# A change to a kernel

A Trainium2 kernel in raw Bass. Each change is traced through the code before it is run; then its result is given, and at the end why.

## The inputs

From the reference program:

~~~python
D_MODEL = 1024
BATCH = 1
SEQ = 128
DEPTH = 1
DEC_BATCH = 1
DEC_SEQ = 256
PAST_LEN = 128
GRID_W = 64
POOL_WIDTH = 512
POOL_GROUPS = 4
POOL_GROUP_DIM = POOL_WIDTH // POOL_GROUPS
POOL_WINDOWS = (2, 4, 8, 16)
MLSTM_HEADS = 4
MLSTM_HEAD_DIM = 128
MLSTM_WIDTH = MLSTM_HEADS * MLSTM_HEAD_DIM
MIX_WIDTH = POOL_WIDTH + MLSTM_WIDTH
N_DIR = 2
GATE_COLS = N_DIR * 2 * MLSTM_HEADS
IN_COLS = POOL_WIDTH + 4 * MLSTM_WIDTH + GATE_COLS
CHUNK = 64
N_EXPERTS = 64
TOP_K = 6
N_EXPERT_GROUPS = 8
TOPK_GROUPS = 4
EXPERT_DIM = 256
SHARED_DIM = 256
ROUTED_SCALE = 2.5
N_MOD = 6
EPS = 1e-6
kernel_name = "hybrid_pool_mlstm_moe_flow_step"
_drawn_inputs = setup_inputs
def setup_inputs(seed: int = 0) -> dict:
    key = jax.random.key(seed)
    ks = jax.random.split(key, 26)
    D = D_MODEL
    H, Dh = MLSTM_HEADS, MLSTM_HEAD_DIM
    def nrm(k, shape, s):
        return jax.random.normal(k, shape, jnp.float32) * s
    def gain(k):
        return 1.0 + nrm(k, (DEPTH, D), 0.05)
    b_i = nrm(ks[0], (DEPTH, N_DIR, 1, H), 0.1)
    b_f = 3.0 + 3.0 * jax.random.uniform(ks[1], (DEPTH, N_DIR, 1, H), jnp.float32)
    return {
        "x_prompt": nrm(ks[2], (BATCH, SEQ, D), 1.0),
        "x_sample": nrm(ks[3], (DEC_BATCH, DEC_SEQ, D), 1.0),
        "state_C": nrm(ks[4], (DEC_BATCH, DEPTH, N_DIR, H, Dh, Dh), 0.3),
        "state_n": nrm(ks[5], (DEC_BATCH, DEPTH, N_DIR, H, Dh), 0.3),
        "state_m": nrm(ks[6], (DEC_BATCH, DEPTH, N_DIR, H), 1.0),
        "c": nrm(ks[7], (DEC_BATCH, D), 1.0),
        "c_ctx": nrm(ks[8], (D,), 1.0),
        "w_ada": nrm(ks[9], (DEPTH, D, N_MOD * D), 0.5 * D ** -0.5),
        "b_ada": nrm(ks[10], (DEPTH, N_MOD * D), 0.1),
        "g_pre_mix": gain(ks[11]),
        "w_in": nrm(ks[12], (DEPTH, D, IN_COLS), D ** -0.5),
        "b_gate": jnp.concatenate([b_i, b_f], axis=2),
        "w_pool": nrm(ks[13], (DEPTH, POOL_GROUPS, POOL_GROUP_DIM, POOL_GROUP_DIM), POOL_GROUP_DIM ** -0.5),
        "pool_scale": 1.0 + nrm(ks[14], (DEPTH, POOL_WIDTH), 0.1),
        "w_out": nrm(ks[15], (DEPTH, MIX_WIDTH, D), MIX_WIDTH ** -0.5),
        "g_post_mix": gain(ks[16]),
        "g_pre_ffn": gain(ks[17]),
        "w_router": nrm(ks[18], (DEPTH, D, N_EXPERTS), D ** -0.5),
        "b_router": nrm(ks[19], (DEPTH, N_EXPERTS), 0.01),
        "w_expert_gu": nrm(ks[20], (DEPTH, N_EXPERTS, D, 2 * EXPERT_DIM), D ** -0.5),
        "w_expert_down": nrm(ks[21], (DEPTH, N_EXPERTS, EXPERT_DIM, D), EXPERT_DIM ** -0.5),
        "w_shared_gu": nrm(ks[22], (DEPTH, D, 2 * SHARED_DIM), D ** -0.5),
        "w_shared_down": nrm(ks[23], (DEPTH, SHARED_DIM, D), SHARED_DIM ** -0.5),
        "g_post_ffn": gain(ks[24]),
    }
def setup_inputs(seed=0):
    import zlib
    import numpy as np
    out = dict(_drawn_inputs(seed))
    spreads = {}
    factors = {'g_post_ffn': 4.048}
    for name, (base, spread) in spreads.items():
        noise = np.random.default_rng([zlib.crc32(name.encode()), seed]).standard_normal(out[name].shape)
        drawn = base * np.exp(spread * noise) if base else spread * noise
        out[name] = __import__('jax').numpy.asarray(drawn.astype(out[name].dtype))
    for name, factor in factors.items():
        out[name] = (out[name] * factor).astype(out[name].dtype)
    return out
~~~

## The kernel

This version passes the check below. Parts that the changes do not touch are left out, as marked.

~~~python
from contextlib import ExitStack
import numpy as np
import concourse.bass as bass
from concourse import mybir
P = 128
D = 1024
NC = D // P
T_CTX, T_LAT = 128, 256
T = T_CTX + T_LAT
NT = T // P
GRID_W = 64
WINDOWS = (2, 4, 8, 16)
H = 4
DH = 128
DV = DH + 1
MW = H * DH
# ... lines 17 to 32 left out
FIXED = 5
# ... lines 34 to 93 left out
LOADS = [RANK_OF[n] for n in range(NE)]
# ... lines 95 to 120 left out
C_IDENT = 0
# ... lines 122 to 157 left out
class Chain:
    def __init__(self, engine, semaphore, count=0):
        self.engine, self.semaphore, self.count = engine, semaphore, count
    def add(self, instruction):
        instruction.then_inc(self.semaphore, 1)
        self.count = self.count + 1
    def wait(self):
        self.engine.wait_ge(self.semaphore, self.count)
    def link(self, instruction):
        self.add(instruction)
        self.wait()
def build_layer(nc, t_in, t_out):
    with ExitStack() as ctx:
        cursor = [(nc.sbuf_base + 31) // 32 * 32]
        def at(name, shape, offset, dt=F32):
            return nc.alloc_sbuf_tensor_at(name, shape, dt, offset=offset)
# ... lines 174 to 183 left out
        def sem(name):
            return ctx.enter_context(nc.semaphore(name))
# ... lines 186 to 202 left out
        hT = place("hT", [P, NC, T])
        w_hi = [at(f"w_hi{k}", [P, NC // 2, MW], tail[k], F32R) for k in range(2)]
        tT_hi = [at(f"tT_hi{k}", [P, NC // 2, T], tail[2 + k], F32R) for k in range(2)]
# ... lines 206 to 211 left out
        modrow = place("modrow", [P, 12, P])
# ... lines 213 to 217 left out
        grow = place("grow", [P, 3, 2, P])
# ... lines 219 to 229 left out
        BC = region(24576)
        Z = region(49152)
# ... lines 232 to 234 left out
        ident = const[:, C_IDENT:C_IDENT + P]
# ... lines 236 to 243 left out
        g_lf = at("g_lf", [36, T], BC + 1536)
        g_t = at("g_t", [36, T], BC + 3072)
        g_b = at("g_b", [36, T], BC + 4608)
# ... lines 247 to 253 stand in the diff
        kw = [at("kw0", [P, DH], BC + 10816), at("kw1", [P, DH], BC + 11328)]
        wg_hi = at("wg_hi", [P, NC, P], BC + 12288, F32R)
        wg_lo = at("wg_lo", [P, NC, P], BC + 16384, F32R)
# ... lines 257 to 263 stand in the diff
        hgT = at("hgT", [P, NC * BATCH, P], BC)
        hgT_over = at("hgT_over", [P, NC, P], BC)
        act_s = at("act_s", [P, 2, P], BC + 16384)
# ... lines 267 to 277 left out
        kT = at("kT", [P, H, T], Z + 18432)
        v1 = at("v1", [P, NT, H, DV], Z + 24576)
        k_tok = at("k_tok", [P, MW], Z + 30784)
        poolm = at("poolm", [P, len(WINDOWS), T_CTX + 2 * T_LAT], Z + 32832)
        c0n = at("c0n", [P, 2 * H, DV], Z + 43072)
        gT = at("gT", [P, 3, NT, 2 * H], Z + 47200)
# ... lines 284 to 290 stand in the diff
                   8: at("ada_acc8", [P, 2, 512], BC + 6144), 9: at("ada_acc9", [P, 2, 512], BC + 10240)}
        h_hi = at("h_hi", [P, NT, NC, P], Z, F32R)
        h_lo = at("h_lo", [P, NT, NC, P], Z + 12288, F32R)
# ... lines 294 to 320 left out
        pool_scale = small[:, 18:22]
        ct = small[:, 22:38].rearrange("p (m c) -> p m c", m=2)
        eps = small[:, 38:39]
        sum_sq2 = small[:, 40:43]
        rstd2 = small[:, 43:46]
        psum = ctx.enter_context(nc.psum_tensor("psum", [P, 8 * 512], F32))
        def bank(b, a=0, z=512):
            return psum[:, 512 * b + a:512 * b + z]
        x_in, ct_in, const_in = sem("x_in"), sem("ct_in"), sem("const_in")
        rows_in, gate_in, pool_in = sem("rows_in"), sem("gate_in"), sem("pool_in")
        state_in, router_in, grow2_in = sem("state_in"), sem("router_in"), sem("grow2_in")
# ... lines 332 to 337 left out
        out_sem, m_out = sem("out_sem"), sem("m_out")
        dve_own, act_own = sem("dve_own"), sem("act_own")
        q_in, sel_ready, ada_part, ada_summed = sem("q_in"), sem("sel_ready"), sem("ada_part"), sem("ada_summed")
        zeroed, sc_ready, sq_ready, xn_ready = sem("zeroed"), sem("sc_ready"), sem("sq_ready"), sem("xn_ready")
        mod_ready, modT_done, modT_ready = sem("mod_ready"), sem("modT_done"), sem("modT_ready")
        mod_a_ready, h1_act, h1_dve = sem("mod_a_ready"), sem("h1_act"), sem("h1_dve")
        wgp_ready, gates_done, z_done, z_act, z_dve = (
            sem("wgp_ready"), sem("gates_done"), sem("z_done"), sem("z_act"), sem("z_dve"))
        abs_ready, soft_ready, scans_ready, w_ready, nat_ready = (
            sem("abs_ready"), sem("soft_ready"), sem("scans_ready"), sem("w_ready"), sem("nat_ready"))
        gT_done, gT_ready, em_ready, ktok_done, ktok_ready = (
            sem("gT_done"), sem("gT_ready"), sem("em_ready"), sem("ktok_done"), sem("ktok_ready"))
        w_lo_last = sem("w_lo_last")
        w_hi_ready, w_lo_ready, half_used = sem("w_hi_ready"), sem("w_lo_ready"), sem("half_used")
        th_ready, tl_ready, mhi_ready = sem("th_ready"), sem("tl_ready"), sem("mhi_ready")
# ... lines 353 to 359 stand in the diff
        yml_ready, mT_done, mT_ready, mods_out, mods_final = (
            sem("yml_ready"), sem("mT_done"), sem("mT_ready"), sem("mods_out"), sem("mods_final"))
# ... lines 362 to 388 left out
        def rows_to_dram(engine, m, first, end, semaphore):
            engine.dma_start(mod_dram[m, first:end, :].rearrange("i (j x) -> j i x", j=4), modrow[m:m + 97:32, first:end, :])\
                .then_inc(semaphore, 16)
        def row_from_dram(engine, dst, m, first, semaphore):
# ... lines 393 to 452 left out
        def low(engine, k):
            w, half = SPLIT[k]
            s = chunk[w] % PSLOTS
            cs = slice(4 * half, 4 * half + 4)
            engine.wait_ge(w_hi_ready, k + 1)
            engine.tensor_tensor(w_lo[s][:, cs, :], w_gu[s][:, cs, :], w_hi[half][:, :, :].bitcast(F32), ALU.subtract)\
                .then_inc(w_lo_ready, 1)
        LAST_HALF = SPLIT.index(("w1", 1))
        LAST_CUT = 6
        def last_low(engine, first, end, semaphore):
            s = chunk["w1"] % PSLOTS
            engine.wait_ge(w_hi_ready, LAST_HALF + 1)
            engine.tensor_tensor(w_lo[s][:, first:end, :], w_gu[s][:, first:end, :],
                                 w_hi[1][:, first - 4:end - 4, :].bitcast(F32), ALU.subtract).then_inc(semaphore, 1)
        def three(t, out, lhs, rhs, start, stop):
            t.matmul(out, lhs[0], rhs[0], start=start, stop=False)
            t.matmul(out, lhs[0], rhs[1], start=False, stop=False)
# ... lines 470 to 475 stand in the diff
            first = T_CTX - 1 if tile == 0 else T - 1 - P * (tile - 1)
            last = first - P
            return slice(first, last if last >= 0 else None, -1)
# ... lines 479 to 543 left out
        def _(sp):
            for i in range(NT):
                src = t_in["x_prompt"][0] if i == 0 else t_in["x_sample"][0, P * (i - 1):P * i, :]
                sp.dma_start(x[:, i, :], src).then_inc(x_in, 16)
            def constants_of_mixer():
                sp.dma_start(poolm[:, :, :].rearrange("p g n -> p (g n)"), t_in["pool_constants"]).then_inc(pool_in, 16)
                sp.dma_start(w_pool[:, :, :], t_in["w_pool"][0].rearrange("g c e -> c g e")).then_inc(pool_in, 16)
                sp.dma_start(c0n[:, :, 0:DH], t_in["state_C"][0, 0].rearrange("d h k v -> k (d h) v")).then_inc(state_in, 16)
                with nc.allow_non_contiguous_dma(reason="a few hundred single values"):
                    sp.dma_start(pool_scale, t_in["pool_scale"][0].rearrange("(g e) -> e g", e=P)).then_inc(pool_in, 16)
                    sp.dma_start(c0n[:, :, DH:DV].rearrange("p r o -> p (r o)"),
                                t_in["state_n"][0, 0].rearrange("d h k -> k (d h)")).then_inc(state_in, 16)
# ... lines 556 to 589 left out
            for k in range(GROUPS):
# ... lines 591 to 595 left out
                for half, h in enumerate(HALF):
                    for n, e in chosen_e.items():
# ... lines 598 to 611 left out
                        src = w_egu[e:e + 1, :, h, :] if LOADS[n] < FIXED else w_egu[bass.ds(e, 1), :, h, :]
# ... lines 613 to 671 left out
            for i in range(NT - 1):
                sp.wait_ge(y_out, i + 1)
                dst = t_out[0][0] if i == 0 else t_out[1][0, P * (i - 1):P * i, :]
                sp.dma_start(dst, x[:, i, :]).then_inc(out_sem, 16)
# ... lines 676 to 680 left out
            sp.wait_ge(m_out, 32)
        @block.scalar
        def _(a):
            own = Chain(a, act_own)
            a.wait_ge(zeroed, 1)
            for m, name in enumerate(("c_ctx", "c")):
                src = (t_in["c_ctx"] if m == 0 else t_in["c"][0]).rearrange("(p c) -> p c", c=NC)
                a.dma_start(ct[:, m, :], src).then_inc(ct_in, 16)
# ... lines 689 to 695 left out
            a.activation(sum_sq, sum_sq, ACT.Sqrt, bias=eps, scale=1.0 / D).then_inc(sq_ready, 1)
# ... lines 697 to 707 left out
            def shifted(c):
                for m, (lo, hi) in enumerate(((0, T_CTX), (T_CTX, T))):
                    a.activation(hT[:, c, lo:hi], psum[:, T * c + lo:T * c + hi], ACT.Identity,
                                 bias=modT[:, 0, c, m:m + 1], scale=modT[:, 1, c, m:m + 1]).then_inc(h1_act, 1)
            def high_tokens(first, end):
# ... lines 713 to 716 left out
                a.activation(tT_hi[first // 4][:, first % 4:end - 4 * (first // 4), :], hT[:, first:end, :], ACT.Copy)\
                    .then_inc(th_ready, 1)
# ... lines 719 to 727 left out
            def z_evac(n):
                w, i = z_units[n]
                wait_unit(a, n)
                if w == "q":
                    a.activation(qT[:, i, :], bank(z_bank(n), 0, T), ACT.Copy).then_inc(z_act, 1)
                elif w == "k":
                    a.activation(kT[:, i, :], bank(z_bank(n), 0, T), ACT.Copy, scale=DH ** -0.5).then_inc(z_act, 1)
                elif w == "u":
                    a.activation(u_tok[:, i, :], bank(z_bank(n)), ACT.Copy).then_inc(z_act, 1)
                else:
                    a.activation(o_tok[:, i, :], bank(z_bank(n)), ACT.Sigmoid).then_inc(z_act, 1)
# ... lines 739 to 742 left out
            a.wait_ge(abs_ready, 1)
            own.link(a.activation(g_t[:, :], g_t[:, :], ACT.Exp, scale=-1.0))
# ... lines 745 to 750 left out
            a.activation(g_t[:, 0:T_CTX], g_u[:, 0:T_CTX], ACT.Exp, bias=g_lf[:, T_CTX - 1:T_CTX]).then_inc(w_ready, 1)
            a.activation(g_t[:, T_CTX:T], g_lf[:, T_CTX:T], ACT.Exp, bias=m0).then_inc(w_ready, 1)
            for d in range(2):
                a.dma_start(t_out[4][0, 0, d].rearrange("(h o) -> h o", o=1),
                            g_b[32 * d:32 * d + H, T_CTX - 1:T_CTX]).then_inc(m_out, 16)
            a.wait_ge(mod_a_ready, 2)
            for m in range(2):
                a.dma_start(grow[m:m + 97:32, 0, :, :], t_in["g_post_ffn"][0].rearrange("(i j x) -> j i x", i=2, j=4))\
                    .then_inc(grow2_in, 16)
            high(6)
            high(7)
            a.wait_ge(gT_ready, 1)
            a.activation(emT[:, :, :], gT[:, 1, :, :], ACT.Exp, scale=-1.0).then_inc(em_ready, 1)
            high(8)
            for n in range(11, 14):
# ... lines 766 to 795 stand in the diff
                a.wait_ge(state_done, n + 1)
                if n >= 2:
                    a.wait_ge(unit_ready, n - 1)
                for i in range(1, NT):
                    a.activation(nd[n % 2][:, i, :], bank(7, DV * (i - 1), DV * i), ACT.Copy,
                                 scale=gT[:, 2, i, row:row + 1]).then_inc(nd_ready, 1)
                a.activation(c0n[:, row, :], bank(7, 2 * DV, 3 * DV), ACT.Copy).then_inc(c_ready, 1)
            def exponentials(n):
# ... lines 804 to 807 left out
                a.activation(kw[n % 2][:, :], k_tok[:, DH * h:DH * (h + 1)], ACT.Copy,
                             scale=gT[:, 2, 0, row:row + 1]).then_inc(kw_ready, 1)
                a.wait_ge(masked, n + 1)
                if n >= 2:
                    a.wait_ge(p_ready, n - 1)
                for b, (ks, qs) in enumerate(blocks(d)):
# ... lines 814 to 821 stand in the diff
                    exponentials(n + 2)
            own.link(a.activation(sum_sq2[:, 0:1], eps, ACT.Sqrt))
            for i in range(NT):
                a.wait_ge(mT_done, i + 1)
                a.activation(tT_hi[1][:, :, P * i:P * i + P], bank(6 + i % 2).rearrange("p (h t) -> p h t", h=H), ACT.Copy)\
                    .then_inc(mhi_ready, 1)
            def norm_mix(i):
# ... lines 829 to 833 left out
                a.activation(sum_sq[:, i:i + 1], sum_sq[:, i:i + 1], ACT.Sqrt, bias=eps, scale=1.0 / D)\
                    .then_inc(msq, 1)
            def norm_x1(i):
                a.wait_ge(x1_ready, i + 1)
                own.link(a.activation(junk[:, :], x[:, i, :], ACT.Square, accum_out=sum_sq2[:, i:i + 1]))
                a.activation(sum_sq2[:, i:i + 1], sum_sq2[:, i:i + 1], ACT.Sqrt, bias=eps, scale=1.0 / D)\
                    .then_inc(xsq, 1)
            def high_part(i):
                a.wait_ge(hp_ready, i + 1)
                a.activation(h_hi[:, i, :, :], hp[:, :].rearrange("p (q c) -> p c q", c=NC), ACT.Copy).then_inc(hi_ready, 1)
            def h2T_evac(i):
                for half in range(2):
                    a.wait_ge(h2T_done, 2 * i + half + 1)
                    a.activation(hT[:, 4 * half:4 * half + 4, P * i:P * i + P],
                                 bank(2 * i + half).rearrange("p (c t) -> p c t", c=4), ACT.Copy).then_inc(h2T_ready, 1)
# ... lines 849 to 859 left out
            a.dma_start(t_out[2][0, 0].rearrange("d h k v -> k (d h) v"), c0n[:, :, 0:DH]).then_inc(out_sem, 16)
            with nc.allow_non_contiguous_dma(reason="a few hundred single values"):
                a.dma_start(t_out[3][0, 0].rearrange("d h k -> k (d h)"),
                            c0n[:, :, DH:DV].rearrange("p r o -> p (r o)")).then_inc(out_sem, 16)
# ... lines 864 to 883 left out
            def f_first(i):
                for n in range(2):
                    a.wait_ge(f_done, 2 * i + n + 1)
                    a.activation(f_acc[:, i, 512 * n:512 * (n + 1)], bank(5 + n), ACT.Copy).then_inc(f_added, 1)
# ... lines 888 to 893 left out
            def hgT_evac(b, c):
                width = P * len(BATCHES[b])
                dst, high_first = columns_of(b, c)
                src = bank(c % 2, 0, width)
                if width == BATCH * P:
                    src = src.rearrange("p (h l q) -> p h l q" if high_first else "p (h l q) -> p l h q", h=2, l=2)
                else:
                    src = src.rearrange("p (g q) -> p g q", q=P)
                a.wait_ge(hgT_done, NC * b + c + 1)
                a.activation(dst, src, ACT.Copy).then_inc(hgT_ready, 1)
# ... lines 904 to 907 left out
            def y_high(s_last, loads, source=Y):
                a.wait_ge(dn_used[s_last], loads + dn_base(s_last))
                a.activation(y_hi[:, :], bank(source, 0, 1024), ACT.Copy).then_inc(yhi_ready, 1)
            def y_high_halves(s_last, loads, source=Y):
                a.wait_ge(first_half_done, 1)
                a.activation(y_hi[:, 0:512], bank(source), ACT.Copy).then_inc(yhi_ready, 1)
                a.wait_ge(dn_used[s_last], loads + dn_base(s_last))
                a.activation(y_hi[:, 512:1024], bank(source + 1), ACT.Copy).then_inc(yhi_ready, 1)
# ... lines 916 to 986 left out
        def _(v):
# ... lines 988 to 990 left out
            own.wait()
            v.memset(eps, EPS).then_inc(zeroed, 1)
            own.add(v.memset(modrow[:, :, :], 0.0))
            v.memset(grow[:, :, :, :], 0.0).then_inc(zeroed, 1)
# ... lines 995 to 1000 left out
            own.wait()
            v.wait_ge(sq_ready, 1)
            own.link(v.reciprocal(rstd, sum_sq))
            for i in range(NT):
                v.tensor_scalar(xn[:, i, :], x[:, i, :], rstd[:, i:i + 1], None, ALU.mult).then_inc(xn_ready, 1)
            def ada_evac(i):
                if i == 0:
                    v.wait_ge(rows_in, 16 * 8)
                if i in ada_acc:
                    v.wait_ge(ada_summed, i - 3)
                    v.tensor_tensor(modrow[:, i, :], ada_out(i), modrow[:, i, :], ALU.add)                        .then_inc(mod_ready, 1)
                    return
                wait_chunk(v, f"a{max(i, 2 + i % 2)}")
                b = 6 + i % 2
                v.tensor_tensor(modrow[:, i, :], bank(b, P * (i % 4), P * (i % 4) + P), modrow[:, i, :], ALU.add)\
                    .then_inc(mod_ready, 1)
            def one_plus(i, g):
                return v.scalar_tensor_tensor(modrow[:, i:i + 2, :], modrow[:, i:i + 2, :], 1.0, grow[:, g, :, :],
                                              ALU.add, ALU.mult)
            def modulation(half):
                ada_evac(half)
                ada_evac(2 + half)
                v.wait_ge(mod_ready, 2 * half + 2)
                v.scalar_tensor_tensor(modrow[:, 2 + half, :], modrow[:, 2 + half, :], 1.0, grow[:, 0, half, :],
                                       ALU.add, ALU.mult).then_inc(mod_a_ready, 1)
# ... lines 1026 to 1030 left out
            def shifted(c):
                if c + 1 in ON_ACT:
                    v.wait_ge(h1_act, 2 * ON_ACT.index(c + 1) + 2)
                for m, (lo, hi) in enumerate(((0, T_CTX), (T_CTX, T))):
                    v.tensor_scalar(hT[:, c, lo:hi], psum[:, T * c + lo:T * c + hi], modT[:, 1, c, m:m + 1],
                                    modT[:, 0, c, m:m + 1], ALU.mult, ALU.add).then_inc(h1_dve, 1)
            def low_tokens(n):
                first, end = PARTS[n]
                v.wait_ge(th_ready, n + 1)
# ... lines 1040 to 1048 left out
            def ada_sums(i, c_first=0, c_end=NC):
# ... lines 1050 to 1052 left out
                if c_first == 0:
# ... lines 1054 to 1058 left out
                    elif i == 5:
                        v.wait_ge(z_act, 4)
                    elif i == 6:
                        v.wait_ge(gates_done, 1)
                    elif i == 7:
                        v.wait_ge(ada_summed, 1)
                    elif i == 9:
                        v.wait_ge(ada_summed, 3)
                for c in range(c_first, c_end):
                    for m in range(2):
                        part = bank((4 if i == 4 else 6) + m)
                        out, w, k = part if c < NC - 1 else ada_acc[i][:, m, :], w_gu[s][:, c, :], scT[:, c, m:m + 1]
                        if c == 0:
                            v.tensor_scalar(out, w, k, None, ALU.mult).then_inc(ada_part, 1)
# ... lines 1073 to 1095 left out
            own.wait()
            v.scalar_tensor_tensor(g_t[:, :], g_lf[:, :], -1.0, g_lf[:, :], ALU.mult, ALU.max).then_inc(abs_ready, 1)
# ... lines 1098 to 1103 left out
            own.wait()
# ... lines 1105 to 1107 left out
            own.wait()
            own.add(v.tensor_scalar(g_lf[:, :], g_mx[:, :], -1.0, None, ALU.mult))
            own.wait()
# ... lines 1111 to 1114 left out
            for n, rows in enumerate((g_u, g_b, g_t)):
                v.tensor_copy(g_nat[0:32, n, :], rows[0:32, :]).then_inc(nat_ready, 1)
                v.tensor_copy(g_nat[32:36, n, 0:T_CTX], rows[32:36, natural(1, 0)]).then_inc(nat_ready, 1)
                v.tensor_copy(g_nat[32:36, n, T_CTX:T], rows[32:36, T - 1:T_CTX - 1:-1]).then_inc(nat_ready, 1)
            ada_sums(6, 0, 5)
            ada_evac(4)
            for n in range(8, 11):
                wait_unit(v, n)
                v.tensor_copy(v1[:, z_units[n][1], :, 0:DH], bank(z_bank(n)).rearrange("p (h e) -> p h e", h=H))\
# ... lines 1124 to 1127 left out
            ada_evac(5)
            ada_sums(7)
            ada_sums(8, 0, 6)
            ada_evac(6)
            ada_evac(7)
# ... lines 1133 to 1152 stand in the diff
                t = nd[n % 2]
                v.wait_ge(nd_ready, (NT - 1) * (n + 1))
                v.wait_ge(pv_done, n + 1)
# ... lines 1156 to 1159 left out
                raw = t[:, :, DH:DV].rearrange("p i o -> p (i o)")
                own.link(v.scalar_tensor_tensor(den, raw, -1.0, raw, ALU.mult, ALU.max))
                own.link(v.tensor_tensor(den, den, emT[:, :, row:row + 1].rearrange("p i o -> p (i o)"), ALU.max))
                own.link(v.reciprocal(rden, den))
                for i in range(NT):
                    dst = hsum[:, i, DH * h:DH * (h + 1)]
                    if d == 0:
                        ins = v.tensor_scalar(dst, t[:, i, 0:DH], rden[:, i:i + 1], None, ALU.mult)
                    else:
                        ins = v.scalar_tensor_tensor(dst, t[:, i, 0:DH], rden[:, i:i + 1], dst, ALU.mult, ALU.add)
                    if i < NT - 1:
                        own.add(ins)
# ... lines 1172 to 1178 stand in the diff
                if n >= 2:
                    v.wait_ge(e_ready, n - 1)
                v.tensor_tensor(em[d][:, :, :], bank(4 + d, 0, T).rearrange("p (i t) -> p i t", i=NT),
                                mask(d).unsqueeze(1).broadcast_to([P, NT, P]), ALU.add).then_inc(masked, 1)
            def probabilities(n):
                h, d = divmod(n, 2)
                v.wait_ge(e_ready, n + 1)
                v.wait_ge(st_done, h + 1)
                if n >= 2:
                    v.wait_ge(pv_done, n - 1)
                sa, sb = 2 * (h % 2), 2 * (h % 2) + 1
                cut = 3 if d == 0 else 2
                rest = bank(sb, P * (cut - 2), 2 * P)
                own.add(v.tensor_tensor(p_t[n % 2][:, 0:cut, :], e_t[n % 2][:, 0:cut, :],
                                        bank(sa, 0, P * cut).rearrange("p (b t) -> p b t", b=cut), ALU.mult))
# ... lines 1194 to 1202 stand in the diff
                    masked_maxima(n + 2)
            outputs(2 * H - 1)
            v.wait_ge(unit_ready, 2 * H)
            for i in range(NT):
                v.tensor_tensor(hsum[:, i, :], hsum[:, i, :], o_tok[:, i, :], ALU.mult).then_inc(yml_ready, 1)
            for i in range(NT):
                v.wait_ge(mhi_ready, i + 1)
                v.tensor_tensor(tT_lo[:, 4:8, P * i:P * i + P], bank(6 + i % 2).rearrange("p (h t) -> p h t", h=H),
                                tT_hi[1][:, :, P * i:P * i + P].bitcast(F32), ALU.subtract).then_inc(mT_ready, 1)
            def bcast(k, i):
                return bc[:, k + 3 * (i > 0), :]
            def mix_normed(i):
# ... lines 1215 to 1219 left out
                v.scalar_tensor_tensor(tn[:, :], bank(2 * i, 0, 1024), rstd[:, i:i + 1], bcast(0, i), ALU.mult, ALU.mult)\
# ... lines 1221 to 1262 left out
            v.wait_ge(mod_ready, 12)
            v.tensor_tensor(modrow[:, 10:12, :], modrow[:, 10:12, :], grow[:, 0, :, :], ALU.mult).then_inc(grow2_ready, 1)
# ... lines 1265 to 1273 left out
            own.wait()
# ... lines 1275 to 1278 left out
            own.wait()
# ... lines 1280 to 1282 left out
            own.wait()
# ... lines 1284 to 1290 left out
            own.wait()
# ... lines 1292 to 1295 left out
            own.wait()
            for i in range(NT):
                own.add(v.max(best[:, i, :], ext[:, i, 0:NE]))
            own.wait()
# ... lines 1300 to 1302 left out
            own.wait()
# ... lines 1304 to 1318 left out
            own.wait()
# ... lines 1320 to 1331 left out
            def rows_of(e, rows, first, width, after=None):
                for i in range(NT):
                    dst = rows[:, i, first:first + width]
# ... lines 1335 to 1393 left out
            def onehot_T(par, ring):
                own.wait()
# ... lines 1396 to 1407 left out
            v.tensor_scalar(diag_s[:, :], ident[0:NE, 0:NE], items[0:NE, 1:2], None, ALU.mult).then_inc(order_item_ready, 1)
# ... lines 1409 to 1416 left out
            own.wait()
# ... lines 1418 to 1432 left out
            def over_items():
                for r in range(ROUNDS):
                    own.add(v.tensor_scalar(flags[:, r, :], part[:, :], float(CAP * r), None, ALU.is_gt))
                own.wait()
# ... lines 1437 to 1450 left out
                v.tensor_scalar(diag_r[:, :], ident[:, 0:N_OVER + 2], items[:, 1:2], None, ALU.mult).then_inc(item_ready, 1)
            def group_act(p, ring, source=GATE):
# ... lines 1453 to 1455 left out
                v.scalar_tensor_tensor(act[:, :, :].rearrange("s j q -> s q j"), sil[:, :].rearrange("s (q j) -> s q j", j=2),
                                       wsl[:, ring:ring + 1], bank(source, F, 2 * F).rearrange("s (q j) -> s q j", j=2),
                                       ALU.mult, ALU.mult).then_inc(a_ready, 1)
            def low_y(p, source=Y):
                v.wait_ge(yhi_ready, p + 1)
                v.tensor_tensor(y_lo[:, :], bank(source, 0, 1024), y_hi[:, :].bitcast(F32), ALU.subtract).then_inc(y_ready, 1)
            def low_y_halves(source):
                for n in range(2):
                    cols = slice(512 * n, 512 * (n + 1))
                    v.wait_ge(yhi_ready, GROUPS + n)
                    v.tensor_tensor(y_lo[:, cols], bank(source + n), y_hi[:, cols].bitcast(F32), ALU.subtract).then_inc(y_ready, 1)
            def f_add(p):
                for c in range(6):
# ... lines 1469 to 1471 left out
                    dst = f_acc[:, i, 512 * n:512 * (n + 1)]
                    v.tensor_tensor(dst, dst, bank(5 + n), ALU.add).then_inc(f_added, 1)
            def over_table():
# ... lines 1475 to 1477 left out
                own.wait()
# ... lines 1479 to 1516 left out
            def f_add_closing(p):
                if p in ADDED:
# ... lines 1519 to 1521 left out
                    dst = f_acc[:, NT - 1, 512:1024]
                    v.tensor_tensor(dst, dst, bank(GATE_CLOSING), ALU.add).then_inc(f_added, 1)
# ... lines 1524 to 1540 left out
            def gated(i, source):
                v.wait_ge(total_done, i + 1)
                v.tensor_tensor(last_t[i][:, :], bank(source, 0, 1024),
                                gate_rows[min(i, 1)][:, :], ALU.mult).then_inc(gated_ready, 1)
            def result(i):
# ... lines 1546 to 1548 left out
                for cols in [slice(0, D)] if i < NT - 1 else [slice(0, 512), slice(512, D)]:
                    v.scalar_tensor_tensor(x[:, i, cols], last_t[i][:, cols], rstd[:, i:i + 1], x[:, i, cols],
                                           ALU.mult, ALU.add).then_inc(y_out, 1)
# ... lines 1552 to 1587 left out
        def _(g):
            g.wait_ge(zeroed, 2)
            ada_rows = t_in["b_ada"][0].rearrange("(i j x) -> j i x", i=12, j=4)
            for m in range(2):
                g.dma_start(modrow[m:m + 97:32, :, :], ada_rows).then_inc(rows_in, 16)
                for n, name in enumerate(("g_pre_mix", "g_post_mix", "g_pre_ffn")):
                    g.dma_start(grow[m:m + 97:32, n, :, :], t_in[name][0].rearrange("(i j x) -> j i x", i=2, j=4))\
                        .then_inc(rows_in, 16)
            low(g, 0)
            g.wait_ge(gu_in[3], 16)
            g.dma_start(wgs[:, :, :], w_in[:, :, 5 * MW:5 * MW + 16]).then_inc(gate_in, 16)
            with nc.allow_non_contiguous_dma(reason="a few single gate and state values"):
                for d in range(2):
                    g.dma_start(b_gate[32 * d:32 * d + H, :], t_in["b_gate"][0, d].rearrange("g h -> h g"))\
# ... lines 1602 to 1613 stand in the diff
                    row_from_dram(g, bc[:, 3 * m + k, :], m, first, bc_in[m])
            low(g, 12)
            last_low(g, 4, LAST_CUT, w_lo_ready)
            g.wait_ge(mods_final, 2)
# ... lines 1618 to 1626 left out
            for m in range(2):
                rows_to_dram(g, m, 10, 12, gate_out)
        @block.tensor
        def _(t):
            def ada(i):
# ... lines 1632 to 1637 left out
                if i >= 4:
                    t.wait_ge(mod_ready, max(i - 1, 4))
                    t.wait_ge(z_act, min(i - 1, 4))
# ... lines 1641 to 1643 left out
                                       scT[:, c, :], w_gu[s][:, c, P * j:P * j + P],
                                       start=(c == 0), stop=(c == NC - 1), tile_position=(0, 32 * j))
                ins.then_inc(gu_used[s], 1)
# ... lines 1647 to 1653 stand in the diff
                for m in range(2):
                    for j in range(4):
                        ins = t.matmul(ada_out(i)[32 * j:32 * j + 32, :],
                                       sel[:, m, :], ada_acc[i][:, m, P * j:P * j + P],
                                       start=(m == 0), stop=(m == 1), tile_position=(0, 32 * j))
                ins.then_inc(ada_summed, 1)
            ada(0)
            t.wait_ge(const_in, 16)
            for i in range(NT):
                t.wait_ge(xn_ready, i + 1)
                for c in range(NC):
                    ins = t.transpose(psum[:, T * c + P * i:T * c + P * i + P], xn[:, i, P * c:P * c + P], ident)
            ada(2)
            def modulation_T(half):
# ... lines 1668 to 1670 left out
                for i in (half, 2 + half):
                    ins = t.matmul(bank(6, P + 8 * i, P + 8 * i + 8), modrow[:, i, :],
                                   ident.rearrange("p (j r) -> p j r", j=4)[:, :, 0:2], start=True, stop=True)
# ... lines 1674 to 1676 left out
            def z_chunk(w):
                units = [n for n, (name, _) in enumerate(z_units) if name == w]
                s = chunk[w] % PSLOTS
                for half in range(2):
                    t.wait_ge(w_lo_ready, SPLIT.index((w, half)) + 1)
                    if w == "q":
                        t.wait_ge(tl_ready, 2 * half + 1)
                    for n in units:
# ... lines 1685 to 1690 left out
                        if half == 0 and prior is not None:
                            if prior in by_act:
                                t.wait_ge(z_act, by_act.index(prior) + 1)
                            else:
                                t.wait_ge(z_dve, by_dve.index(prior) + 1)
                        for j in range(4):
# ... lines 1697 to 1699 left out
                            if w in "qk":
                                cols = slice(DH * i, DH * (i + 1))
                                ins = three(t, bank(z_bank(n), 0, T), (w_hi[half][:, j, cols], w_lo[s][:, c, cols]),
                                            (tT_hi[half][:, j, :], tT_lo[:, c, :]), c == 0, c == NC - 1)
                            else:
                                cols = slice(P * i, P * (i + 1))
                                ins = three(t, bank(z_bank(n)), (tT_hi[half][:, j, cols], tT_lo[:, c, cols]),
                                            (w_hi[half][:, j, :], w_lo[s][:, c, :]), c == 0, c == NC - 1)
                        if half:
# ... lines 1709 to 1714 stand in the diff
                z_chunk(w)
                if w == "q":
                    t.wait_ge(wgp_ready, 4)
                    for c in range(NC):
                        ins = three(t, bank(6, 0, T), (wg_hi[:, c, :], wg_lo[:, c, :]),
                                    (tT_hi[c // 4][:, c % 4, :], tT_lo[:, c, :]), c == 0, c == NC - 1)
                    ins.then_inc(gates_done, 1)
                if w == "k":
                    ada_total(4)
# ... lines 1724 to 1729 stand in the diff
                    t.wait_ge(mod_ready, 5)
                    t.wait_ge(w_ready, 2)
                    t.wait_ge(nat_ready, 9)
                    for a_ in range(3):
                        for tile in range(NT):
                            col = T + 24 * a_ + 8 * tile
                            ins = t.matmul(bank(1, col, col + 2 * H), g_nat[:, a_, P * tile:P * tile + P],
                                           ident[0:36, 0:64].rearrange("p (d r) -> p d r", d=2)[:, :, 0:H],
# ... lines 1738 to 1750 stand in the diff
                cols = slice(P * g, P * g + P)
                b = bank(2 + g % 2, 0, T)
                t.matmul(b[:, 0:T_CTX], u_tok[:, 0, cols], poolm[:, g, 0:T_CTX], start=True, stop=True)
                for k in range(2):
# ... lines 1755 to 1774 stand in the diff
                sa, sb = 2 * (h % 2), 2 * (h % 2) + 1
                t.matmul(bank(sa, 0, P), kT[:, h, 0:P], qT[:, h, 0:P], start=True, stop=True)
                t.matmul(bank(sa, P, 3 * P), kT[:, h, P:2 * P], qT[:, h, P:T], start=True, stop=True)
                t.matmul(bank(sb, 0, 2 * P), kT[:, h, 2 * P:T], qT[:, h, P:T], start=True, stop=True)\
                    .then_inc(st_done, 1)
            def minus_maxima(n):
                h, d = divmod(n, 2)
                if n >= 2:
                    t.wait_ge(e_ready, n - 1)
                q = slice(32 * d, 32 * d + H)
# ... lines 1785 to 1795 stand in the diff
                products(t, n)
                if n % 2 and n // 2 + 2 < H:
                    scores(n // 2 + 2)
            def wo_step(n, half, i):
                s = chunk[f"w{n}"] % PSLOTS
                for j in range(4):
                    c = 4 * half + j
                    cols = slice(P * i, P * (i + 1))
                    ins = three(t, bank(2 * i + n), (tT_hi[half][:, j, cols], tT_lo[:, c, cols]),
# ... lines 1805 to 1811 left out
            t.wait_ge(w_lo_ready, SPLIT.index(("w0", 0)) + 1)
# ... lines 1813 to 1830 left out
            t.wait_ge(w_lo_ready, SPLIT.index(("w0", 1)) + 1)
# ... lines 1832 to 1834 left out
            t.wait_ge(w_lo_ready, SPLIT.index(("w1", 0)) + 1)
            wo_step(1, 0, 0)
            wo_step(1, 0, 1)
            t.wait_ge(w_lo_ready, LAST_HALF + 1)
# ... lines 1839 to 1894 left out
            t.wait_ge(mod_ready, 12)
# ... lines 1896 to 2191 left out
def kernel(**inputs):
# ... lines 2193 to 2200 left out
    for key, a in arrays.items():
        t_in[key[3:]] = nc.dram_tensor(key, a.shape, mybir.dt.from_np(a.dtype), kind="ExternalInput").ap()
    t_out = [nc.dram_tensor(f"out_{i}", shape, F32, kind="ExternalOutput").ap() for i, shape in enumerate(_OUTS)]
# ... lines 2204 to 2206 left out
~~~

## The check

Each version is built for the chip and then run in the instruction-level simulator with its race detector on. The run must end, and the outputs must be finite and agree with the reference within bounds. A version can fail by a data race, a semaphore race, a deadlock, NaN or inf, wrong values, a read of memory that it has not written, or a refusal by the build. The simulator fills memory that was never written with NaN and refuses most reads of bytes that still belong to an earlier tile.

## Change 1, to the kernel above

~~~diff
--- before.py
+++ after.py
@@ -247,7 +247,7 @@
         g_u = at("g_u", [36, T], BC + 6144)
         g_mx = at("g_mx", [36, T], BC + 7680)
         em = [at("em0", [P, NT, P], BC), at("em1", [P, NT, P], BC + 9280)]
-        ident_r = at("ident_r", [36, 36], BC + 1536, F32R)
+        ident_r = at("ident_r", [36, 36], BC + 23552, F32R)
         mx_hi = at("mx_hi", [36, T], BC + 3072, F32R)
         mx_lo = at("mx_lo", [36, T], BC + 4608, F32R)
         nd = [at("nd0", [P, NT, DV], BC + 6144), at("nd1", [P, NT, DV], BC + 7712)]
@@ -257,7 +257,7 @@
         wgs = at("wgs", [P, NC, 16], BC + 20480)
         e_t = [at("e0", [P, 4, P], BC + 15104), at("e1", [P, 4, P], BC + 17152)]
         p_t = [at("p0", [P, 4, P], BC + 19200), at("p1", [P, 4, P], BC + 21248)]
-        dT = [at("dT0", [P, T], BC + 15104), at("dT1", [P, T], BC + 17152)]
+        dT = [at("dT0", [P, T], BC + 6144), at("dT1", [P, T], BC + 7712)]
         w_pool = at("w_pool", [P, len(WINDOWS), P], BC + 21248)
         g_nat = at("g_nat", [36, 3, T], BC + 15104)
         bc = at("bc", [P, 6, D], BC)
@@ -284,7 +284,7 @@
         emT = at("emT", [P, NT, 2 * H], Z + 47488)
         modT = at("modT", [P, 2, NC, 2], Z + 47584)
         def ada_out(i):
-            return bank(5 if i in (5, 7) else 1, 0, P)
+            return bank(5 if i in (5, 7) else 6 if i == 9 else 1, 0, P)
         sel = at("sel", [P, 2, 32], BC + 23296)
         ada_acc = {4: at("ada_acc4", [P, 2, 512], Z), 5: at("ada_acc5", [P, 2, 512], Z + 4096),
                    6: at("ada_acc6", [P, 2, 512], BC + 10240), 7: at("ada_acc7", [P, 2, 512], Z),
@@ -353,7 +353,7 @@
         dT_done, dT_ready, yp_done, yp_ready = sem("dT_done"), sem("dT_ready"), sem("yp_done"), sem("yp_ready")
         st_done, nm_done, masked, e_ready, p_ready = (
             sem("st_done"), sem("nm_done"), sem("masked"), sem("e_ready"), sem("p_ready"))
-        mx_ready = sem("mx_ready")
+        mx_ready, mxlo_ready, mxhi_ready, yp_first = sem("mx_ready"), sem("mxlo_ready"), sem("mxhi_ready"), sem("yp_first")
         pv_read, state_done = sem("pv_read"), sem("state_done")
         pv_done, nd_ready, unit_ready, kw_ready, c_ready = (
             sem("pv_done"), sem("nd_ready"), sem("unit_ready"), sem("kw_ready"), sem("c_ready"))
@@ -470,6 +470,9 @@
             return t.matmul(out, lhs[1], rhs[0], start=False, stop=stop)
         SH_BANK = [0, 2, 4]
         STEPS = 9
+        MAXIMA = ((slice(0, 32), slice(0, T), slice(0, T)),
+                  (slice(32, 36), slice(0, T_CTX), slice(T_CTX - 1, None, -1)),
+                  (slice(32, 36), slice(T_CTX, T), slice(T - 1, T_CTX - 1, -1)))
         def natural(d, tile):
             if d == 0:
                 return slice(P * tile, P * tile + P)
@@ -766,30 +769,18 @@
                 z_evac(n)
             high(9)
             high(10)
+            for rows, dst, src in MAXIMA:
+                a.activation(mx_hi[rows, dst], g_lf[rows, src], ACT.Copy).then_inc(mxhi_ready, 1)
             a.wait_ge(ada_summed, 4)
             for n in range(14, 17):
                 z_evac(n)
+            own.link(a.activation(sum_sq2[:, 0:1], eps, ACT.Exp))
             high(11)
             a.wait_ge(ktok_done, 1)
             a.activation(k_tok[:, :], bank(0), ACT.Copy).then_inc(ktok_ready, 1)
-            a.wait_ge(pool_in, 48)
-            def pool_out(g):
-                a.wait_ge(yp_done, g + 1)
-                a.activation(hT[:, g, :], bank(4 + g % 2, 0, T), ACT.Copy, scale=pool_scale[:, g:g + 1])\
-                    .then_inc(yp_ready, 1)
-            for g in range(4):
-                a.wait_ge(dT_done, g + 1)
-                if g >= 2:
-                    a.wait_ge(yp_done, g - 1)
-                a.activation(dT[g % 2][:, :], bank(2 + g % 2, 0, T), ACT.Copy).then_inc(dT_ready, 1)
-                if g >= 1:
-                    pool_out(g - 1)
-            pool_out(3)
-            a.wait_ge(mods_final, 2)
-            for m in range(2):
-                rows_to_dram(a, m, 4, 10, mods_out)
-            a.wait_ge(yp_ready, 4)
-            a.activation(tT_hi[0][:, :, :], hT[:, 0:4, :], ACT.Copy).then_inc(th_ready, 1)
+            def high_pool():
+                a.wait_ge(yp_ready, 3)
+                a.activation(tT_hi[0][:, :, :], hT[:, 0:4, :], ACT.Copy).then_inc(th_ready, 1)
             def numerators(n):
                 h, d = divmod(n, 2)
                 row = H * d + h
@@ -814,8 +805,13 @@
                     src = em[d][:, qs, :] if ks == qs else bank(4 + d, P * qs, P * qs + P)
                     ins = a.activation(e_t[n % 2][:, b, :], src, ACT.Exp, bias=gT[:, 0, ks, row:row + 1])
                 ins.then_inc(e_ready, 1)
+            a.wait_ge(ada_summed, 6)
+            a.wait_ge(pool_in, 48)
             exponentials(0)
+            a.wait_ge(yp_done, 1)
+            a.activation(hT[:, 0, :], bank(6, 0, T), ACT.Copy, scale=pool_scale[:, 0:1]).then_inc(yp_first, 1)
             exponentials(1)
+            high_pool()
             for n in range(2 * H):
                 numerators(n)
                 if n + 2 < 2 * H:
@@ -1133,20 +1129,20 @@
             ada_sums(8, 6)
             ada_sums(9)
             ada_evac(8)
-            v.wait_ge(m_out, 32)
-            for rows, dst in ((slice(0, 32), slice(0, T)), (slice(32, 36), slice(0, T_CTX)), (slice(32, 36), slice(T_CTX, T))):
-                if rows.start == 0:
-                    src = g_lf[rows, :]
-                else:
-                    src = g_lf[rows, natural(1, 0)] if dst.start == 0 else g_lf[rows, T - 1:T_CTX - 1:-1]
-                own.link(v.tensor_copy(mx_hi[rows, dst], src))
-                own.add(v.tensor_tensor(mx_lo[rows, dst], src, mx_hi[rows, dst].bitcast(F32), ALU.subtract))
-            own.wait()
             v.tensor_copy(ident_r[:, :], const[0:36, C_IDENT:C_IDENT + 36]).then_inc(mx_ready, 1)
-            ada_evac(9)
-            v.wait_ge(mod_ready, 10)
-            v.tensor_tensor(modrow[:, 4:6, :], modrow[:, 4:6, :], grow[:, 1, :, :], ALU.mult).then_inc(mods_final, 1)
-            one_plus(8, 2).then_inc(mods_final, 1)
+            def difference(g):
+                v.wait_ge(dT_done, g + 1)
+                if g >= 2:
+                    v.wait_ge(yp_done, g - 1)
+                v.tensor_copy(dT[g % 2][:, :], bank(2 + g % 2, 0, T)).then_inc(dT_ready, 1)
+            def pool_out(g):
+                v.wait_ge(yp_done, g + 1)
+                v.tensor_scalar(hT[:, g, :], bank(6 + g % 2, 0, T), pool_scale[:, g:g + 1], None, ALU.mult)\
+                    .then_inc(yp_ready, 1)
+            def modulations():
+                v.wait_ge(mod_ready, 10)
+                v.tensor_tensor(modrow[:, 4:6, :], modrow[:, 4:6, :], grow[:, 1, :, :], ALU.mult).then_inc(mods_final, 1)
+                one_plus(8, 2).then_inc(mods_final, 1)
             def outputs(n):
                 h, d = divmod(n, 2)
                 row = H * d + h
@@ -1172,7 +1168,7 @@
                 ins.then_inc(unit_ready, 1)
                 own.wait()
             v.wait_ge(em_ready, 1)
-            v.wait_ge(yp_ready, 4)
+            v.wait_ge(pool_in, 48)
             def masked_maxima(n):
                 d = n % 2
                 v.wait_ge(nm_done, n + 1)
@@ -1194,9 +1190,20 @@
                 v.tensor_tensor(p_t[n % 2][:, cut:4, :], e_t[n % 2][:, cut:4, :],
                                 rest.rearrange("p (b t) -> p b t", b=4 - cut), ALU.mult).then_inc(p_ready, 1)
             masked_maxima(0)
+            ada_evac(9)
+            difference(0)
             masked_maxima(1)
+            difference(1)
+            difference(2)
+            probabilities(0)
+            pool_out(1)
+            difference(3)
+            pool_out(2)
+            modulations()
+            pool_out(3)
             for n in range(2 * H):
-                probabilities(n)
+                if n:
+                    probabilities(n)
                 if n >= 1:
                     outputs(n - 1)
                 if n + 2 < 2 * H:
@@ -1602,12 +1609,23 @@
                         .then_inc(gate_in, 16)
                     g.dma_start(m0[32 * d:32 * d + H, :], t_in["state_m"][0, 0, d].rearrange("(h o) -> h o", o=1))\
                         .then_inc(gate_in, 16)
-            for k in range(1, 12):
+            for k in range(1, 8):
+                low(g, k)
+            g.wait_ge(m_out, 32)
+            g.wait_ge(mxhi_ready, 3)
+            g.wait_ge(w_lo_ready, 8)
+            for n, (rows, dst, src) in enumerate(MAXIMA):
+                g.tensor_tensor(mx_lo[rows, dst], g_lf[rows, src], mx_hi[rows, dst].bitcast(F32), ALU.subtract)\
+                    .then_inc(mxlo_ready, 1)
+                g.wait_ge(mxlo_ready, n + 1)
+            for k in range(8, 12):
                 low(g, k)
             g.wait_ge(th_ready, len(PARTS) + 1)
             g.tensor_tensor(tT_lo[:, 0:4, :], hT[:, 0:4, :], tT_hi[0][:, :, :].bitcast(F32), ALU.subtract).then_inc(tl_ready, 1)
+            g.wait_ge(mods_final, 2)
+            for m in range(2):
+                rows_to_dram(g, m, 4, 10, mods_out)
             g.wait_ge(mods_out, 32)
-            g.wait_ge(m_out, 32)
             g.wait_ge(unit_ready, 2 * H)
             for m in range(2):
                 for k, first in enumerate((4, 8, 6)):
@@ -1647,7 +1665,7 @@
             def ada_total(i):
                 wait_chunk(t, f"a{i}")
                 t.wait_ge(sel_ready, 2)
-                t.wait_ge(mod_ready, i if i in (4, 9) else i - 1)
+                t.wait_ge(mod_ready, i if i == 4 else min(i - 1, 7))
                 t.wait_ge(z_act, 8)
                 if i >= 6:
                     t.wait_ge(gT_ready, 1)
@@ -1709,6 +1727,12 @@
                             ins.then_inc(gu_used[s] if n in ends else z_done, 1)
                     if half == 0:
                         ins.then_inc(half_used, 1)
+            def keys_T():
+                t.wait_ge(z_act, 8)
+                t.wait_ge(abs_ready, 1)
+                for h in range(H):
+                    ins = t.transpose(bank(0, DH * h, DH * (h + 1)), kT[:, h, 0:P], ident)
+                ins.then_inc(ktok_done, 1)
             for w in "qkvou":
                 if w == "k":
                     wait_chunk(t, "a4")
@@ -1724,6 +1748,7 @@
                 if w == "o":
                     ada_total(6)
                     ada_total(7)
+                    keys_T()
                 if w == "u":
                     ada_total(8)
                 if w == "v":
@@ -1738,13 +1763,9 @@
                                            start=True, stop=True)
                     ins.then_inc(gT_done, 1)
                     ada_total(5)
-            t.wait_ge(z_act, 8)
-            t.wait_ge(abs_ready, 1)
-            for h in range(H):
-                ins = t.transpose(bank(0, DH * h, DH * (h + 1)), kT[:, h, 0:P], ident)
-            ins.then_inc(ktok_done, 1)
             t.wait_ge(pool_in, 48)
             t.wait_ge(z_act, 14)
+            t.wait_ge(mod_ready, 8)
             def differences(g):
                 if g >= 2:
                     t.wait_ge(dT_ready, g - 1)
@@ -1755,20 +1776,15 @@
                     ins = t.matmul(b[:, T_CTX:T], u_tok[:, 1 + k, cols],
                                    poolm[:, g, T_CTX + T_LAT * k:T_CTX + T_LAT * (k + 1)], start=(k == 0), stop=(k == 1))
                 ins.then_inc(dT_done, 1)
-            differences(0)
-            for g in range(4):
-                if g < 3:
-                    differences(g + 1)
-                if g == 1:
-                    ada_total(9)
+            def pooled(g):
                 t.wait_ge(dT_ready, g + 1)
-                if g >= 2:
-                    t.wait_ge(yp_ready, g - 1)
-                t.matmul(bank(4 + g % 2, 0, T), w_pool[:, g, :], dT[g % 2][:, :], start=True, stop=True).then_inc(yp_done, 1)
-            t.wait_ge(state_in, 32)
-            t.wait_ge(yp_ready, 4)
-            t.wait_ge(ktok_ready, 1)
-            t.wait_ge(mod_ready, 10)
+                if g == 0:
+                    t.wait_ge(mod_ready, 10)
+                if g == 2:
+                    t.wait_ge(yp_first, 1)
+                if g == 3:
+                    t.wait_ge(yp_ready, 1)
+                t.matmul(bank(6 + g % 2, 0, T), w_pool[:, g, :], dT[g % 2][:, :], start=True, stop=True).then_inc(yp_done, 1)
             def scores(h):
                 if h >= 2:
                     t.wait_ge(p_ready, 2 * (h - 1))
@@ -1785,11 +1801,25 @@
                 row = ident_r[q, 32 * d + h:32 * d + h + 1].broadcast_to([H, P])
                 t.matmul(bank(4 + d, 0, T), row, mx_hi[q, :], start=True, stop=False)
                 t.matmul(bank(4 + d, 0, T), row, mx_lo[q, :], start=False, stop=True).then_inc(nm_done, 1)
+            ada_total(9)
             t.wait_ge(mx_ready, 1)
+            t.wait_ge(mxlo_ready, 3)
             minus_maxima(0)
+            differences(0)
             minus_maxima(1)
+            differences(1)
+            pooled(0)
+            differences(2)
+            t.wait_ge(ktok_ready, 1)
             scores(0)
+            pooled(1)
+            differences(3)
+            pooled(2)
+            pooled(3)
+            t.wait_ge(dT_ready, 4)
             scores(1)
+            t.wait_ge(yp_ready, 3)
+            t.wait_ge(state_in, 32)
             for n in range(2 * H):
                 if n + 2 < 2 * H:
                     minus_maxima(n + 2)
~~~

### Trace

1. The hunks, in order:
- `ident_r` moves from BC+1536 to BC+23552, and `dT` moves to BC+6144/7712.
- `ada_out(9)` moves to bank 6.
- New semaphores are `mxlo_ready`, `mxhi_ready` and `yp_first`. A `MAXIMA` table is added.
- ACT gains three `mx_hi` copies after `high(10)` and an Exp link. The pool evacuation loop and `rows_to_dram` leave ACT, and `high_pool` is added.
- ACT gains `ada_summed` ≥ 6 before `exponentials(0)`. It evacuates pool unit 0 between `exponentials(0)` and `exponentials(1)`.
- DVE drops the mx split. It gains `difference`, `pool_out` and `modulations` among the maxima.
- GpSimd runs `low` 1..7, waits `m_out`, `mxhi_ready` 3 and `w_lo_ready` 8, computes `mx_lo`, then runs `low` 8..11. It takes over the `mods_out` DMAs.
- PE changes the `mod_ready` wait of `ada_total`, runs `keys_T` after "o", and interleaves maxima, differences, pooled and scores.

2. Byte layout. `sel` is [P,2,32] at BC+23296, ending at 23552. `ident_r` takes 144 bytes, 23552..23696, below the region's 24576. `w_pool` covers 21248..23296. `dT0` is 6144..7680 and `dT1` 7712..9248, inside `ada_acc8` (6144..10240). The DVE writes `dT` only after `dT_done`, and PE issues `differences(0)` after `ada_total(8)`, whose matmuls read `ada_acc8`. PE matmuls complete in program order, so this is ordered.

3. Does `p_t[1]` (21248..23296) overwrite `w_pool` too early? `probabilities(1)` stands after `pool_out(3)`, which waits `yp_done` ≥ 4. All four `pooled` matmuls have then read `w_pool`.

4. `nd0` (6144..7692) against `dT0`: `numerators(0)` on ACT waits `state_done` 1. PE reaches that product only after `pooled(3)`, so the `dT` reads are finished.

5. `kw0` at 10816 lies in `ada_acc9` (10240..14336). The new `a.wait_ge(ada_summed, 6)` covers it: totals 4, 5, 6, 7, 8 and 9 make six increments. `em1` (9280..10816) waits `nm_done` 2, which PE gives after `ada_total(9)`.

6. `mx_hi` overlays `g_t`, and `mx_lo` overlays `g_b`. ACT writes `mx_hi` after `a.wait_ge(gT_ready, 1)`. PE made `gT_done` after `t.wait_ge(nat_ready, 9)`, so the DVE copies are past. `mx_lo` waits `m_out` ≥ 32, both DMA completions from `g_b`, plus `mxhi_ready` 3. The operands are in SBUF, so GpSimd may take them.

7. The new GpSimd waits sit between `low(7)` and `low(8)`, so they need care. The lines are:
`for k in range(1, 8): low(g, k)`, `g.wait_ge(m_out, 32)`, `g.wait_ge(mxhi_ready, 3)`, `g.wait_ge(w_lo_ready, 8)`.
`w_lo_ready` counts `low(0)`..`low(7)` as 8, which is met. `mxhi_ready` comes only from the three ACT copies, and these follow `high(9)` and `high(10)`. Can ACT finish `high(10)` while `low(8)` has not run?

8. Which halves are 8 and 10? The PE order is q, k, v, o, u, then w0 and w1: seven chunks of two halves, fourteen entries. GpSimd agrees. It issues `low` 0..12 and then `last_low`, which adds the increment PE meets with `LAST_HALF + 1`, so `LAST_HALF` is 13. The SPLIT table itself is left out. With the PE order, entry 8 is ("u", 0), 9 is ("u", 1), and 10 is ("w0", 0).

9. What does `high(10)` write? There are only two `w_hi` buffers, and `low` and `z_chunk` both index them by half. Entry 10 has half 0, so it goes into `w_hi[0]`, where entry 8 stands. That content has two readers. `low(8)` reads `w_hi[half]` in its subtraction. PE's `z_chunk("u")` reads it after `t.wait_ge(w_lo_ready, SPLIT.index((w, half)) + 1)`, which is 9, and then gives `half_used`. So `w_hi[0]` is free only after `low(8)` has completed. The body of `high` is left out, but `half_used` and `w_lo_ready` are the visible counters that could protect the buffer, and both need `low(8)`.

10. Running it by hand:
- First trips: `high(0)` and `high(1)` fill the buffers, and `low(0)` and `low(1)` follow. `high(2)` needs `low(0)`, which stands before any new wait.
- Middle: `high(8)` needs `low(6)` and PE's o half 0, which needs `w_lo_ready` 7. `high(9)` needs `low(7)` and PE's o half 1. `low(7)` is issued before the new wait, so both go through.
- Then `high(10)` needs PE's u half 0, which needs `w_lo_ready` 9. The count is 8. GpSimd stands at `mxhi_ready` ≥ 3 with value 0. ACT stands in `high(10)`, in front of the copies. PE stands at `w_lo_ready` ≥ 9.

11. Could another engine supply the ninth `w_lo_ready`? The printed callers of `low` are all on `g`, and the old range 1..12 exclusive with `low(0)` and `low(12)` covers every entry exactly once. A second issuer would break those counts. In the earlier kernel GpSimd waited `m_out` only after `low(11)`, so the cycle is new. Could `high(10)` go without the wait? Then it would overwrite `w_hi[0]` before `low(8)` and PE read it, a race and lost data; the earlier kernel, which passes, must already guard that.

12. The remaining places. PE's new `mod_ready` ≥ 7 for `ada_total(9)`, together with `t.wait_ge(mod_ready, 8)` before it, leaves bank 6 to be judged by `wait_chunk(t, f"a{i}")`; `ada_evac` order on DVE gives eight before evacuation 8. `pooled(0)` writes bank 6 after `mod_ready` 10, when `ada_out(9)` has been read. `pooled(2)` reuses it after `yp_first`, and `pooled(3)` reuses bank 7 after `yp_ready` 1, from `pool_out(1)`. The tail counts match: `yp_ready` has three increments and both waits ask for 3. GpSimd learns about ACT's copy of group 0 through `th_ready`, which comes from ACT after it.

13. Can `masked_maxima(0)`, `difference` and `pooled` form a cycle of their own? `pooled(0)` needs `dT_ready` 1 and `mod_ready` 10; DVE gives both before `masked_maxima(1)`, and PE issued `minus_maxima(1)` earlier. `probabilities(0)` needs `st_done` 1, from `scores(0)`, which comes after `differences(2)`, and that waits only `dT_ready` 1. No cycle arises there.

14. Weighing. One fault was found: GpSimd withholds `low(8)` until ACT has passed `high(10)`, and `high(10)` needs the buffer whose readers depend on `low(8)`. It does not depend on timing. A race would stand in its place only if the hidden `high` had no guard, which is unlikely. The forecast is a hang of ACT, GpSimd and PE, with DVE following, before the mixer stage.

Verdict before the run: it deadlocks (chance of passing: 6 in 100).

### Result

The version deadlocked.

~~~text
DeadlockException: Deadlock detected!
simulate(): machine quiescent with 11 timeline(s) still parked — deadlock:
  Core 0: ACT waits for PE, PE waits for PL, PL waits for ACT.
  The program has branches, so an instruction said to be still to come may never run.
  Core 0: ACT is stuck at I-1960 (Activation, kernel.py:708): half_used (Sem172) is 4 and must be >= 5. PE I-7730 (Matmult, kernel.py:470) would add 1, but comes 36 instructions after I-7692, where PE is stuck; 2 more instructions would add to it.
  Core 0: PE is stuck at I-7692 (EventSemaphore, just before kernel.py:468): w_lo_ready (Sem171) is 8 and must be >= 9. PL I-7036 (TensorTensor, kernel.py:458) would add 1, but comes 5 instructions after I-7028, where PL is stuck; 5 more instructions would add to it.
  Core 0: PL is stuck at I-7028 (EventSemaphore, just before kernel.py:1618): mxhi_ready (Sem187) is 0 and must be >= 3. ACT I-1961 (Activation, kernel.py:773) would add 1, but comes 1 instruction after I-1960, where ACT is stuck; 2 more instruc
~~~

## Trying a fix

Step 10 found this cycle. ACT in `high(10)` sees `half_used` 4 of 5, PE in u half 0 sees `w_lo_ready` 8 of 9, and GpSimd sees `mxhi_ready` 0 of 3. The three copies need only `gT_ready`, so they can precede `high(10)`.

~~~diff
--- before.py
+++ after.py
@@ -769,7 +769,7 @@
                 z_evac(n)
             high(9)
-            high(10)
             for rows, dst, src in MAXIMA:
                 a.activation(mx_hi[rows, dst], g_lf[rows, src], ACT.Copy).then_inc(mxhi_ready, 1)
+            high(10)
             a.wait_ge(ada_summed, 4)
             for n in range(14, 17):
~~~

`high(9)` needs only `low(7)` and o half 1, both reachable before the GpSimd wait, so the copies release `low(8)`. The old readers of `g_t` are still behind `gT_ready`, and no count or byte changes. The interleaved pool and maxima order shows no printed cycle. The remaining risk is a race that the deadlock hid, likely in a left-out tenant of bank 0, bank 6 or the new `ident_r` bytes. Chance of passing: 76 in 100.

The patched version failed with a data race.

~~~text
RaceCondition: Single-core race (core 0)
READ(k_tok_149) without proper synchronization with prior op WRITE(k_tok_149) which is Activation instruction #56, but this READ is only synchronized with Activation instructions through #54.
Prior Instruction I-1977 : ACT Activation wait:S[ktok_done]>=1 out=[dt.float32@k_tok_149_set:[[512, 128], [1, 512]]] in=[dt.float32@psum_set:[[4096, 128], [1, 512]], 0, 1, 0] func=ActivationFunctionType.Copy  update:S[ktok_ready]++1
Current Instruction I-1980 : ACT Activation wait:S[pool_in]>=48 out=[dt.float32@kw0_117_set:[[128, 128], [1, 128]]] in=[dt.float32@k_tok_149_set:[[512, 128], [1, 128]], 0, dt.float32@gT_152_set+48:[[72, 128], [1, 1]], 0] func=ActivationFunctionType.Copy  update:S[kw_ready]++1
~~~

### A second try, on top of the first

The run shows that the first deadlock is gone and that a race it hid now appears. ACT I-1977 copies bank 0 into `k_tok` and increments `ktok_ready`; ACT I-1980, in `exponentials(0)`, reads `k_tok` for `kw[0]`. The write is Activation #56, and the read is synchronized only through #54. Between them stand `ada_summed` >= 6 and `pool_in` >= 48, and neither follows the copy. The wait on `masked` comes after the read. Before the change, ACT waited for `yp_ready` >= 4, counted by its own later activations, so the copy was past; the change removed that wait. The repair must order the copy's completion before the first read. A wait for `ktok_ready` >= 1 before `exponentials(0)` does this and also serves `kw[1]`. The other read of an ACT result, `hT` group 0 in `high_pool`, is ordered through `yp_first`, `pooled(2)`, `pool_out(2)` and `yp_ready`.

~~~diff
--- before.py
+++ after.py
@@ -808,4 +808,5 @@
             a.wait_ge(ada_summed, 6)
             a.wait_ge(pool_in, 48)
+            a.wait_ge(ktok_ready, 1)
             exponentials(0)
             a.wait_ge(yp_done, 1)
~~~

The copy's single increment makes the count exactly 1, and ACT issues it before the wait, so no cycle can arise. `ktok_done` comes from `keys_T`, which PE runs before u. All later `kw` reads inherit the order. The risk left is another race that this one hid, for instance in left-out buffer reuse around `hsum`; the printed pool buffers and banks check out, which makes a pass likely. Chance of passing: 80 in 100.

The patched version passed the check.

The run confirms the two patches together; the patched version was not run on a chip. They cure both faults: the copies no longer stand behind `high(10)`, and `k_tok` is read for `kw[0]` only after the copy into it has finished. No move of work is taken back. ACT gives up only a start of `exponentials(0)` before that completion. The first try's guess at left-out tenants missed: the race lay in printed lines. What that try says `high(9)` needs rests on the left-out body of `high`. The first result bears out that ACT gets past it, since ACT stood in `high(10)` while GpSimd stood at its new wait.

## Why change 1 failed

Each stream passes its waits in program order, so an increment that stands behind a blocked wait cannot come. The code and the message give this rule. Before the change, GpSimd ran `low` 1..11 ahead of its `m_out` wait and DVE made the split. A chip would hang too (not run). The Trainium skill's page "Debugging Trainium Hangs" names unsatisfiable semaphore waits as a usual cause.

The second fault has its own rule, given by the race report: issue order on one engine does not make an earlier write visible to a later read. The read needs a wait or an explicit drain that covers the write. The old `a.wait_ge(yp_ready, 4)` did this for `k_tok` without naming it, since ACT raised that count itself after the copy. The change gave that count to DVE, with group 0 left on ACT under `yp_first`, and left no wait that covers the copy before the read. The wait on `ktok_ready` names the dependency directly.

The trace in hindsight. The forecast of a deadlock was right, and steps 7 to 10 decided it. One detail is loose: step 11 says that `low` covers every entry once, but it covers 0 to 12, and entry 13 is `last_low`'s, as step 8 says. Step 8's fourteen entries recount: 8 done, the `low(8)` increment, and "5 more instructions" make 14. Steps 8, 9 and 11 rested on left-out lines, namely SPLIT's table and the body of `high`. The first result settles the guard: ACT does wait, on `half_used`, so the unguarded overwrite considered in step 11 does not arise.

The trace missed the race. Step 1 notes that the pool loop leaves ACT, but no step asks what the removed wait on `yp_ready` had ordered. Step 14's "One fault was found" was one short. The PE, DVE and ACT orders that steps 12 and 13 closed were not all reached by the first run; the patched version leaves the PE and DVE orders unchanged and passes with them.

To carry over. When work moves to another engine and brings a new wait there, list what stands before the awaited increment on its own engine, and check that none of it needs, directly or through a third engine, what stands behind the new wait. When the move also removes a wait from the old engine, list every write and every read that the wait had covered, that engine's own included, and check that each later read of such a write, and each later overwrite of the same bytes, is still ordered after its completion, as by a wait or an explicit drain.
